# Two transformer blocks with dual attention branches, gated merges, SwiGLU and RMSNorm

A Trainium2 kernel in Tile, and a series of changes to it. Each change is traced through the code, then its result is given.

The kernel carries 256 tokens as two 128-row tiles `x[0]` and `x[1]` through two blocks, each a pair of attention branches joined by `merge` and followed by `ffn`, and ends in a normalised store. `weights` loads a weight block into a `raw` tile and splits it into a high and a low F32R part, and `feat` and `tok` form each of their products from three matmul passes into PSUM banks. The PE runs in written order under `tc.manual_schedule`, while the other engines may reorder ready work except where `keep_in_program_order` pins it. Tiles share slots by tag: 8 `ps` banks, 3 `raw`, 4 each of `wh` and `wl`, 3 `sil`, 2 each of `acth` and `actl`, and idle activation slots such as `gate0`, `soft` and `qk` hold weights while no activation needs them. Data dependencies and slot releases, turned into semaphores when the kernel is built, order everything else.

## The inputs

The reference program's inputs, by name, type and shape:

~~~text
x: float32 [1, 256, 1024]
pre_mix_w: float32 [1, 1024]
w_in: float32 [1, 1024, 5120]
b_gate: float32 [1, 2048]
lambda_q1: float32 [1, 64]
lambda_k1: float32 [1, 64]
lambda_q2: float32 [1, 64]
lambda_k2: float32 [1, 64]
subln_w: float32 [1, 128]
rpb: float32 [1, 8, 15, 31]
w_branch_a: float32 [1, 512, 1024]
w_branch_b: float32 [1, 512, 1024]
w_out: float32 [1, 1024, 1024]
post_mix_w: float32 [1, 1024]
pre_ffn_w: float32 [1, 1024]
w_gate: float32 [1, 1024, 2816]
w_up: float32 [1, 1024, 2816]
w_down: float32 [1, 2816, 1024]
post_ffn_w: float32 [1, 1024]
positions_2: int32 [1, 256]
ln_mix_2: float32 [1, 1024]
w_in_2: float32 [1, 1024, 4272]
mla_norm_cq_2: float32 [1, 384]
mla_w_uq_2: float32 [1, 384, 768]
mla_norm_ckv_2: float32 [1, 256]
mla_w_ukv_2: float32 [1, 256, 1024]
mla_w_o_2: float32 [1, 512, 1024]
gla_w_gate2_2: float32 [1, 16, 256]
gla_b_gate_2: float32 [1, 256]
gla_norm_2: float32 [1, 128]
gla_w_o_2: float32 [1, 512, 1024]
w_out_2: float32 [1, 1024, 1024]
ln_ffn_2: float32 [1, 1024]
ffn_w_gate_2: float32 [1, 1024, 2816]
ffn_w_up_2: float32 [1, 1024, 2816]
ffn_w_down_2: float32 [1, 2816, 1024]
final_norm_2: float32 [1024]
~~~

## The kernel

This version passes the check below. Parts that the changes do not touch are left out, as marked.

~~~python
from contextlib import ExitStack
import numpy as np
import concourse.bass as bass
import concourse.tile as tile
from concourse import mybir
from concourse.masks import make_identity
F32 = mybir.dt.float32
F32R = mybir.dt.float32r
BF16 = mybir.dt.bfloat16
I32 = mybir.dt.int32
U8 = mybir.dt.uint8
AF = mybir.ActivationFunctionType
ALU = mybir.AluOpType
AX = mybir.AxisListType
P = 128
D = 1024
S = 256
KD = D // P
EPS = 1e-6
NEG = -1e30
NFF = 11
P2 = 100
PR = 100
CH = 2048
LEVELS = (32, 16, 8, 4, 2, 1)
INV_FREQ = (
# ... lines 27 to 57 left out
def body(tc, I, out, probe=None):
    nc = tc.nc
    V, A, G, T = nc.vector, nc.scalar, nc.gpsimd, nc.tensor
    ctx = ExitStack()
    with ctx:
        cst = ctx.enter_context(tc.tile_pool(name="cst", bufs=1))
        wp = ctx.enter_context(tc.tile_pool(name="wp", bufs=3))
        sb = ctx.enter_context(tc.tile_pool(name="sb", bufs=1))
        sm = ctx.enter_context(tc.tile_pool(name="sm", bufs=4))
        pp = ctx.enter_context(tc.tile_pool(name="pp", bufs=8, space=bass.MemoryType.PSUM))
        ctx.enter_context(tc.manual_schedule(engines={mybir.EngineType.PE}))
        uid = [0]
        def nm(s):
            uid[0] += 1
            return f"{s}_{uid[0]}"
        def bank():
            return pp.tile([P, 512], F32, tag="ps", name=nm("ps"))
        def acc():
            return bank(), bank()
        def small(shape, dt=F32):
            return sm.tile(list(shape), dt, tag=f"s{shape[-1]}_{len(shape)}", name=nm("s"), bufs=12 if shape[-1] == 1 else 6)
        def const(name, shape, dt=F32, bcast=False):
            t = cst.tile(list(shape), dt, tag=name, name=name)
            G.dma_start(out=t, in_=I[name].to_broadcast(list(shape)) if bcast else I[name])
            return t
        norm_w = {}
        def load_norm(name, src, eng=G):
            w = sb.tile([P, D], F32, tag="normw", name=nm("normw"), bufs=2)
            eng.dma_start(out=w, in_=src.to_broadcast([P, D]))
            norm_w[name] = w
        x = []
        for t in range(2):
            x.append(sb.tile([P, D], F32, tag="x", name=nm("x"), bufs=2))
        def load_x(t):
            for c in range(0, D, 512):
                nc.sync.dma_start(out=x[t][:, c:c + 512], in_=I["x"][0, t * P:(t + 1) * P, c:c + 512])
        load_x(0)
        load_norm("pre_mix", I["pre_mix_w"], nc.sync)
        one = cst.tile([P, 1], F32, tag="one", name="one")
        G.memset(one, 1.0)
        eps = cst.tile([P, 1], F32, tag="eps", name="eps")
        G.memset(eps, EPS)
        ident = cst.tile([P, P], F32, tag="ident", name="ident")
        make_identity(nc, ident)
        rows = cst.tile([32, P], F32, tag="rows", name="rows")
# ... lines 103 to 111 left out
        cols = cst.tile([P, 32], F32, tag="cols", name="cols")
        halfcols = cst.tile([P, 32], F32, tag="halfcols", name="halfcols")
        subln = cst.tile([P, 1], F32, tag="subln", name="subln")
        def col(name, k=0):
            c = col_of[name] + k
            return cols[:, c:c + 1]
        def make_cols():
            cp = bank()
            T.transpose(cp[:, :32], rows, ident[:32, :32])
            V.tensor_copy(cols, cp[:, :32])
            V.tensor_scalar(out=halfcols, in0=cols, scalar1=0.5, scalar2=None, op0=ALU.mult)
            V.tensor_scalar(out=subln, in0=col("subln_w"), scalar1=1.0 - (0.8 - 0.6), scalar2=None, op0=ALU.mult)
        dist = const("c_dist", [P, 2, S])
        colmask = const("c_colmask", [P, 64])
        lv = sb.tile([P, 4, 64], F32, tag="ropet", name="lv")
        for i, name in enumerate(("lambda_q1", "lambda_k1", "lambda_q2", "lambda_k2")):
            G.dma_start(out=lv[:, i, :], in_=I[name].to_broadcast([P, 64]))
        neglam = cst.tile([P, 1], F32, tag="neglam", name="neglam")
        def make_lambda():
            lprod = cst.tile([P, 2, 64], F32, tag="lprod", name="lprod")
            lsum = cst.tile([P, 2], F32, tag="lsum", name="lsum")
            lexp = cst.tile([P, 2], F32, tag="lexp", name="lexp")
# ... lines 134 to 142 left out
        for hd, (tag, bufs) in enumerate([("at", 3)] * 3 + [("sog", 2)] * 2 + [("gq", 1), ("gk", 1), ("bc", 1)]):
            bias = sb.tile([P, 6, 64], F32, tag=tag, name=nm("nab"), bufs=bufs)
# ... lines 145 to 151 left out
        rope_c = cst.tile([P, 2, 32], F32, tag="rope_c", name="rope_c")
        rope_s = cst.tile([P, 2, 32], F32, tag="rope_s", name="rope_s")
        levels = cst.tile([P, 8, P], U8, tag="levels", name="levels")
        late = {}
        def load_second():
            late["causal"] = const("c_causal", [P, S])
            late["inv"] = const("c_inv", [P, 16], bcast=True)
            late["pos"] = cst.tile([P, 2], I32, tag="pos", name="pos")
            G.dma_start(out=late["pos"], in_=I["positions_2"].rearrange("o (t p) -> p (o t)", p=P))
            late["w2"] = cst.tile([16, S], F32, tag="w2", name="w2")
            G.dma_start(out=late["w2"], in_=I["gla_w_gate2_2"][0])
            late["levels"] = sb.tile([P, 8 * P], F32, tag="xn", name="levels_f", bufs=2)
            G.dma_start(out=late["levels"], in_=I["c_levels"])
        def make_second():
            tc.keep_in_program_order(V.tensor_copy(levels.rearrange("p l i -> p (l i)"), late["levels"]))
            posf = cst.tile([P, 2], F32, tag="posf", name="posf")
            tc.keep_in_program_order(V.tensor_copy(posf, late["pos"]))
            halfpi = cst.tile([P, 1], F32, tag="halfpi", name="halfpi")
            G.memset(halfpi, float(np.pi / 2))
            ang = cst.tile([P, 2, 16], F32, tag="ang", name="ang")
            turns = cst.tile([P, 2, 16], F32, tag="turns", name="turns")
            step = cst.tile([P, 2, 16], F32, tag="step", name="step")
# ... lines 174 to 179 left out
            for i in range(4):
                if i < 3:
                    e = np.floor(np.log2(rest)) - 7
                    part = float(np.floor(rest / 2.0 ** e) * 2.0 ** e)
                else:
                    part = float(np.float32(rest))
                rest -= part
                V.tensor_scalar(out=step, in0=turns, scalar1=part, scalar2=None, op0=ALU.mult)
                V.tensor_tensor(ang, ang, step, op=ALU.subtract)
            pi32 = float(np.nextafter(np.float32(np.pi), np.float32(0)))
            V.tensor_scalar(out=ang, in0=ang, scalar1=pi32, scalar2=-pi32, op0=ALU.min, op1=ALU.max)
            A.activation(out=rope_s[:, :, 16:32], in_=ang, func=AF.Sin)
            V.tensor_scalar(out=rope_s[:, :, 0:16], in0=rope_s[:, :, 16:32], scalar1=-1.0, scalar2=None, op0=ALU.mult)
            A.activation(out=step, in_=ang, func=AF.Abs)
            A.activation(out=rope_c[:, :, 0:16], in_=step, func=AF.Sin, scale=-1.0, bias=halfpi)
            V.tensor_copy(rope_c[:, :, 16:32], rope_c[:, :, 0:16])
        def weights(w, r0, nk, c0, n, cut, slots=None, by=None, pin=False, apart=False):
            hi_op, lo_eng = by or (A.copy, V)
            kept = tc.keep_in_program_order if pin else lambda i: i
            raw = wp.tile([P, CH], F32, tag="raw", name=nm("raw"), bufs=3)
            rv = raw[:, :nk * n].rearrange("p (k c) -> p k c", k=nk)
            ld = nk // 2 if apart else nk
            for k in range(0, nk, ld):
                nc.sync.dma_start(out=rv[:, k:k + ld, :], in_=w[0, r0 + k * P:r0 + (k + ld) * P, c0:c0 + n].rearrange(
                    "(k p) c -> p k c", p=P))
            if slots == "misc":
                tags = (("at", 3),) * 3 + (("sog", 2),) * 2 + (("gq", 1), ("gk", 1), ("bc", 1))
                rooms = [sb.tile([P, 512], F32R, tag=tag, name=nm("wm"), bufs=bufs) for tag, bufs in tags]
                for j in range(4):
                    rp = raw[:, j * 512:(j + 1) * 512]
                    kept(hi_op(rooms[j], rp))
                    kept(lo_eng.tensor_tensor(out=rooms[4 + j], in0=rp, in1=rooms[j].bitcast(F32), op=ALU.subtract))
                return lambda e, i, c, width: rooms[4 * e + 2 * i + c // 512]
            parts = []
            step = (nk + 1) // 2 if cut == "k" else n // 2 if cut == "c" else nk
            for o in range(0, n if cut == "c" else nk, step):
                if cut == "c":
                    rp = rv[:, :, o:o + step]
                else:
                    rp = rv[:, o:min(o + step, nk), :]
                kp, np_ = rp.shape[1], rp.shape[2]
                slot = slots[len(parts)] if slots else "w"
                if slot == "w":
                    pr = [wp.tile([P, CH // 2], F32R, tag=f"w{e}", name=nm(f"w{e}"), bufs=4) for e in "hl"]
                elif slot == "qk":
                    pr = [sb.tile([P, CH // 2], F32R, tag="qk", name=nm(f"w{e}"), bufs=4) for e in "hl"]
                else:
                    both = sb.tile([P, 2, CH // 2], F32R, tag=slot, name=nm("wb"), bufs=2 if slot == "soft" else 1)
                    pr = [both[:, 0], both[:, 1]]
                pr = [q[:, :kp * np_].rearrange("p (k c) -> p k c", k=kp) for q in pr]
                kept(hi_op(pr[0], rp))
                kept(lo_eng.tensor_tensor(out=pr[1], in0=rp, in1=pr[0].bitcast(F32), op=ALU.subtract))
                parts.append(pr)
            def get(e, i, c, width):
                if cut == "c":
                    return parts[c // step][e][:, i, c % step:c % step + width]
                return parts[i // step][e][:, i % step, c:c + width]
            return get
        def split(dst, src, sl, scale=None):
            hi, lo = dst
            if scale is None:
                A.copy(sl(hi), src)
                V.tensor_tensor(sl(lo), src, sl(hi).bitcast(F32), op=ALU.subtract)
            else:
                A.activation(out=sl(hi), in_=src, func=AF.Copy, scale=scale)
                V.scalar_tensor_tensor(out=sl(lo), in0=src, scalar=scale, in1=sl(hi).bitcast(F32),
                                       op0=ALU.mult, op1=ALU.subtract)
        def pair(k, tag, bufs=1, both=False):
            if both:
                t = sb.tile([P, 2, k, S], F32R, tag=tag, name=nm(tag), bufs=bufs)
                return t[:, 0], t[:, 1]
            one_tag = bufs > 2
            return tuple(sb.tile([P, k, S], F32R, tag=tag if one_tag else tag + e, name=nm(tag), bufs=bufs) for e in "hl")
        def passes(ks):
            return [(i, k, 0, b) for i, k in ks for b in range(2)] + [(i, k, 1, 0) for i, k in ks]
        def feat(o, w, c, x, ks, first=True, last=True):
            n = 0
            for i, k, a, b in passes(ks):
                T.matmul(o, w(a, i, c, P), x[b][:, k, :],
                         start=first and n == 0, stop=last and n == 3 * len(ks) - 1)
                n += 1
        def tok(o, x, t, w, c, n, ks, first=True, last=True):
            m = 0
            for i, k, a, b in passes(ks):
                T.matmul(o, x[a][:, k, t * P:(t + 1) * P], w(b, i, c, n),
                             start=first and m == 0, stop=last and m == 3 * len(ks) - 1)
                m += 1
        kk = [(k, k) for k in range(KD)]
        def newton(sd, vm):
            r0, q, r = small([P, 1]), small([P, 1]), small([P, 1])
            V.reciprocal(r0, sd)
            V.scalar_tensor_tensor(out=q, in0=r0, scalar=r0, in1=vm, op0=ALU.mult, op1=ALU.mult)
            V.scalar_tensor_tensor(out=r, in0=q, scalar=1.5, in1=r0, op0=ALU.add, op1=ALU.mult)
            return r
        def rstd_row(src, n):
            ss, sd, vm = small([P, 1]), small([P, 1]), small([P, 1])
            scr = sb.tile([P, 512], BF16, tag="scr", name=nm("scr"), bufs=1)
            A.activation(out=scr[:, :n], in_=src, func=AF.Square, accum_out=ss)
            A.activation(out=sd, in_=ss, func=AF.Sqrt, scale=1.0 / n, bias=eps)
            V.tensor_scalar(out=vm, in0=ss, scalar1=-0.5 / n, scalar2=-0.5 * EPS, op0=ALU.mult, op1=ALU.add)
            return newton(sd, vm)
        def square_sums(ss, src, width, n):
            scr = sb.tile([P, width, n], F32, tag="scr", name=nm("scr"), bufs=1)
            A.activation(out=scr.rearrange("p h e -> p (h e)"), in_=src, func=AF.Square)
            V.tensor_reduce(out=ss, in_=scr, op=ALU.add, axis=AX.X)
        def rsqrt(ss, width, n):
            v = small([P, width])
            V.tensor_scalar(out=v, in0=ss, scalar1=1.0 / n, scalar2=EPS, op0=ALU.mult, op1=ALU.add)
            y = small([P, width])
            g = small([P, width], I32)
            V.tensor_scalar(out=g, in0=v.bitcast(I32), scalar1=1, scalar2=None, op0=ALU.logical_shift_right)
            V.tensor_scalar(out=y.bitcast(I32), in0=g, scalar1=-1.0, scalar2=float(0x5F3759DF), op0=ALU.mult, op1=ALU.add)
            V.tensor_scalar(out=v, in0=v, scalar1=-0.5, scalar2=None, op0=ALU.mult)
            for _ in range(3):
                q = small([P, width])
                V.tensor_tensor(q, y, y, op=ALU.mult)
                V.tensor_tensor(q, q, v, op=ALU.mult)
                z = small([P, width])
                V.scalar_tensor_tensor(out=z, in0=q, scalar=1.5, in1=y, op0=ALU.add, op1=ALU.mult)
                y = z
            return y
        def transposed(srcs, t, dst, k0, scale=None, part=P, cuts=False):
            step = 2 if cuts else len(srcs)
            for o in range(0, len(srcs), step):
                b = bank()
                n = min(step, len(srcs) - o)
                for j in range(n):
                    T.transpose(b[:part, j * P:(j + 1) * P], srcs[o + j], ident)
                split(dst, b[:part, :n * P].rearrange("p (j q) -> p j q", j=n),
                      lambda d: d[:part, k0 + o:k0 + o + n, t * P:(t + 1) * P], scale)
        def scaled_rstd(dst, src, w, n):
            sa, sc = small([P, 1]), small([P, 1])
            b0, bm, vm = small([P, 1]), small([P, 1]), small([P, 1])
            sd = small([P, 1])
            for a, acc_ in zip(src, (sa, sc)):
                scr = sb.tile([P, 512], BF16, tag="scr", name=nm("scr"), bufs=1)
                A.activation(out=scr, in_=a, func=AF.Square, accum_out=acc_)
            V.tensor_tensor(dst[0], src[0], w[0], op=ALU.mult)
            V.tensor_scalar(out=b0, in0=sa, scalar1=1.0 / n, scalar2=EPS, op0=ALU.mult, op1=ALU.add)
            V.tensor_scalar(out=bm, in0=sa, scalar1=-0.5 / n, scalar2=-0.5 * EPS, op0=ALU.mult, op1=ALU.add)
            V.tensor_tensor(dst[1], src[1], w[1], op=ALU.mult)
            A.activation(out=sd, in_=sc, func=AF.Sqrt, scale=1.0 / n, bias=b0)
            V.scalar_tensor_tensor(out=vm, in0=sc, scalar=-0.5 / n, in1=bm, op0=ALU.mult, op1=ALU.add)
            return newton(sd, vm)
        def halves(a):
            return [a[:, 0:512], a[:, 512:1024]]
        def norm_to(xt, w, t, dst):
            xn = sb.tile([P, D], F32, tag="xn", name=nm("xn"), bufs=2)
            r = scaled_rstd(halves(xn), halves(xt), halves(w), D)
            for g, a in enumerate(halves(xn)):
                V.tensor_scalar(out=a, in0=a, scalar1=r, scalar2=None, op0=ALU.mult)
                transposed([a[:, j * P:(j + 1) * P] for j in range(4)], t, dst, 4 * g, cuts=g == 0)
        def first_norm(xt, w, t, dst):
            sa, sc, b0, sd, ss, vm = (small([P, 1]) for _ in range(6))
            for a, acc_ in zip(halves(xt), (sa, sc)):
                scr = sb.tile([P, 512], BF16, tag="scr", name=nm("scr"), bufs=1)
                A.activation(out=scr, in_=a, func=AF.Square, accum_out=acc_)
            V.tensor_scalar(out=b0, in0=sa, scalar1=1.0 / D, scalar2=EPS, op0=ALU.mult, op1=ALU.add)
            A.activation(out=sd, in_=sc, func=AF.Sqrt, scale=1.0 / D, bias=b0)
            V.tensor_scalar(out=vm, in0=sc, scalar1=1.0 / D, scalar2=b0, op0=ALU.mult, op1=ALU.add)
            V.tensor_scalar(out=vm, in0=vm, scalar1=-0.5, scalar2=None, op0=ALU.mult)
            r = newton(sd, vm)
            xn = sb.tile([P, D], F32, tag="xn", name=nm("xn"), bufs=2)
            for g, (a, b, c) in enumerate(zip(halves(xn), halves(xt), halves(w))):
                V.scalar_tensor_tensor(out=a, in0=b, scalar=r, in1=c, op0=ALU.mult, op1=ALU.mult)
                transposed([a[:, j * P:(j + 1) * P] for j in range(4)], t, dst, 4 * g, cuts=g == 0)
        def add_normed(o, w, xt):
            on = sb.tile([P, D], F32, tag="xn", name=nm("xn"), bufs=2)
            r = scaled_rstd(halves(on), o, halves(w), D)
            for a, b in zip(halves(on), halves(xt)):
                V.scalar_tensor_tensor(out=b, in0=a, scalar=r, in1=b, op0=ALU.mult, op1=ALU.add)
            return xt
        def add_plain(o, xt):
            for g, b in enumerate(halves(xt)):
                V.tensor_tensor(b, o[g], b, op=ALU.add)
            return xt
        root = cst.tile([P, 1], F32, tag="root", name="root")
        def ready_root(after):
            A.activation(out=root, in_=after, func=AF.Square)
            A.activation(out=root, in_=root, func=AF.Sqrt)
        def down(accs, x, w, first, last, tiles=(0, 1)):
            for t in tiles:
                for h in range(2):
                    tok(accs[t][h], x, t, w, h * 512, 512, [(0, 0), (1, 1)], first, last)
        DOWN_SLOTS = (("gate0", "gate1"), ("soft", "soft"), ("qk", "qk"))
        def finish(accs, pend):
            n = len(pend) - 1
            order = [(0, h, i) for i in range(n + 1) for h in range(2)] + [(1, 0, 0), (1, 1, 0)]
            order += [(1, h, i) for h in range(2) for i in range(1, n + 1)]
            for t, h, i in order:
                a, d = pend[i]
                tok(accs[t][h], a, t, d, h * 512, 512, [(0, 0), (1, 1)], False, i == n)
        BY = ((A.copy, V), (A.copy, G))
        BX = ((A.copy, V), (V.tensor_copy, G))
        def start_weights(w, c0, n):
            return [weights(w, 512 * q, 4, c0, n, "k", by=BX[q], pin=True) for q in range(2)]
        def next_weights(w, c0, n):
            return [weights(w, 512 * q, 4, c0, n, "k", (s, s), by=BY[q], pin=True)
                    for q, s in enumerate(("qk", "soft"))]
        def ffn(prep, wg, wu, wd, hooks={}):
            h = pair(KD, "h")
            accs = []
            ah = sb.tile([P, 4, S], F32R, tag="va", name=nm("ah"))
            al = sb.tile([P, 4, S], F32R, tag="vb", name=nm("al"))
            g = start_weights(wg, 0, 512)
            def down_weights(i):
                return weights(wd, i * S, 2, 0, D, "k", "misc" if i == NFF - 1 else DOWN_SLOTS[i % 3], pin=i < 2)
# ... lines 387 to 395 left out
            for gb, ub in gu:
                sil = sb.tile([P, 512], F32, tag="sil", name=nm("sil"), bufs=3)
# ... lines 398 to 401 left out
            for i in range(2, NFF):
# ... lines 403 to 405 left out
                u = weights(wu, 0, KD, i * S, S, "c")
                gb, ub = bank(), bank()
                for o, w in ((gb, g), (ub, u)):
                    for c in range(2):
                        feat(o[:, c * S:(c + 1) * S], w, c * P, h, kk)
                    if i == 2 and o is gb:
                        for t in range(2):
                            transposed([sils[t][:, j * P:(j + 1) * P] for j in range(4)], t, (ah, al), 0)
                if i < NFF - 2:
                    if not accs:
                        accs = [acc(), acc()]
                    for a, j in pend:
                        down(accs, a, down_weights(j), first=j == 0, last=False)
                    pend = []
                sil = sb.tile([P, 512], F32, tag="sil", name=nm("sil"), bufs=3)
                with tc.high_priority(offset=P2):
                    A.activation(out=sil, in_=gb, func=AF.Silu)
                    V.tensor_tensor(sil, sil, ub, op=ALU.mult)
                if i == NFF - 3:
                    a = (sb.tile([P, 2, S], F32R, tag="va", name=nm("ah")), sb.tile([P, 2, S], F32R, tag="vb", name=nm("al")))
                else:
                    a = pair(2, "act", bufs=2)
                with tc.high_priority(offset=P2):
                    split(a, sil.rearrange("p (k q) -> p k q", k=2), lambda d: d)
                pend.append((a, i))
            ready_root(a[0].bitcast(F32)[:, 0, 0:1])
            finish(accs, [(a, down_weights(j)) for a, j in pend])
            return accs
        pool_of_work = []
        def fill(n):
            while n and pool_of_work:
                try:
                    next(pool_of_work[0])
                    n -= 1
                except StopIteration:
                    pool_of_work.pop(0)
        def proj_feat(w, c0, n, x, evac):
            ahead = weights(w, 0, KD, c0, S, "c")
            for c in range(c0, c0 + n, S):
                wt = ahead
                if c + S < c0 + n:
                    ahead = weights(w, 0, KD, c + S, S, "c")
                b = bank()
                for j in range(2):
                    feat(b[:, j * S:(j + 1) * S], wt, j * P, x, kk)
                    if j == 1:
                        evac((c - c0) // P, b)
                    yield
        def proj_tok(w, c0, n, x, accs, half):
            for g in range(2):
                wt = weights(w, 4 * P * g, 4, c0, n, "k")
                for t in range(2):
                    tok(accs[t][half][:, :n], x, t, wt, 0, n, [(i, 4 * g + i) for i in range(4)],
                        first=g == 0, last=g == 1)
                    yield
        def run(gen):
            for _ in gen:
                pass
        A.activation(out=root, in_=one, func=AF.Sqrt)
        w_in = I["w_in"]
        h = pair(KD, "h")
        accv = [[bank(), None], [bank(), None]]
        wv = [weights(w_in, 0, 4, 1024, 512, "k", apart=True)]
        load_x(1)
        wv.append(weights(w_in, 512, 4, 1024, 512, "k", apart=True))
        for t in range(2):
            first_norm(x[t], norm_w["pre_mix"], t, h)
            for q in range(2):
                tok(accv[t][0], h, t, wv[q], 0, 512, [(i, 4 * q + i) for i in range(4)], q == 0, q == 1)
        if probe:
            probe("h", h[0].bitcast(F32)); probe("h_l", h[1].bitcast(F32))
        qk = {}
        for name in ("qa", "ka", "qb", "kb"):
            qk[name] = sb.tile([P, 4, S], F32, tag="qk", name=name, bufs=4)
        slopes = [2.0 ** (-2.0 * (i + 1)) for i in range(4)]
        def evac_qa(c, b):
            for j in range(2):
                V.tensor_scalar(out=qk["qa"][:, c + j, :], in0=b[:, j * S:(j + 1) * S],
                                scalar1=0.125 / slopes[c + j], scalar2=None, op0=ALU.mult)
        def evac_to(name, scale):
            def f(c, b):
                V.tensor_scalar(out=qk[name][:, c:c + 2, :], in0=b.rearrange("p (k q) -> p k q", k=2),
                                scalar1=scale, scalar2=None, op0=ALU.mult)
            return f
# ... lines 490 to 495 left out
        va = sb.tile([P, 2, 512], F32, tag="va", name="va")
        vb = sb.tile([P, 2, 512], F32, tag="vb", name="vb")
# ... lines 498 to 500 left out
        slope_t = cst.tile([P, 4, 2], F32, tag="slope_t", name="slope_t")
# ... lines 502 to 504 left out
        def diff_scores(t):
            e = sb.tile([P, 4, 2, S], F32, tag="soft", name=nm("soft"), bufs=2)
# ... lines 507 to 534 left out
        def blocks(srcs):
            b = bank()
            for j, s in enumerate(srcs):
                T.transpose(b[:, j * P:(j + 1) * P], s, ident)
            pt = sb.tile([P, 512], F32, tag="pt", name=nm("pt"), bufs=3)
            A.copy(pt, b)
            return pt
        def diff_values(t):
# ... lines 543 to 552 left out
            on = sb.tile([P, 4, P], F32, tag="on", name=nm("on"), bufs=2)
# ... lines 554 to 561 left out
        def near_scores(heads):
            if not eb:
                for _ in range(2):
                    eb.append(sb.tile([P, 8, S], F32, tag="soft", name=nm("soft"), bufs=2))
# ... lines 566 to 589 left out
        def values(e, r, nkt, v):
# ... lines 591 to 593 left out
            def step(hg):
                pts[hg] = blocks([e[:, (4 * hg + j) // nkt, (4 * hg + j) % nkt * P:((4 * hg + j) % nkt + 1) * P]
                                  for j in range(4)])
            def use(hg):
                for j in range(4):
                    hd, kt = (4 * hg + j) // nkt, (4 * hg + j) % nkt
                    T.matmul(o[:, hd * 64:(hd + 1) * 64], pts[hg][:, j * P:(j + 1) * P],
                             v(kt, hd), start=kt == 0, stop=kt == nkt - 1)
# ... lines 602 to 610 left out
            on = sb.tile([P, 4, P], F32, tag="on", name=nm("on"), bufs=2)
# ... lines 612 to 614 left out
        def spread(on, t, y, scale=None):
            transposed([on[:, j, :] for j in range(4)], t, y, 0, scale)
        gates = [sb.tile([P, KD, S], F32, tag=f"gate{i}", name=f"gate{i}") for i in range(2)]
        def evac_gate(i, bias, gates):
            k0 = col_of["b_gate"] + i * KD
            def f(c, b):
                if bias:
                    for j in range(2):
                        A.activation(out=gates[i][:, c + j, :], in_=b[:, j * S:(j + 1) * S], func=AF.Tanh,
                                     scale=0.5, bias=halfcols[:, k0 + c + j:k0 + c + j + 1])
                else:
                    A.activation(out=gates[i][:, c:c + 2, :], in_=b.rearrange("p (k q) -> p k q", k=2),
                                 func=AF.Tanh, scale=0.5)
            return f
# ... lines 629 to 665 left out
        def merge(wa, wb, wo, xa, xb, gates):
            accs = []
            k4 = [(k, k) for k in range(4)]
            pend = []
            ahead = [weights(w, 0, 4, 0, 512, "c") for w in (wa, wb)]
            for cc in range(2):
                a, bw = ahead
                for pr in range(2):
                    ab, bb = bank(), bank()
                    k = 4 * cc + 2 * pr
                    m = []
                    for i, (o, w, y) in enumerate(((ab, a, xa), (bb, bw, xb))):
                        for j in range(2):
                            feat(o[:, j * S:(j + 1) * S], w, (2 * pr + j) * P, y, k4)
                        if k == 0:
                            ahead[i] = weights((wa, wb)[i], 0, 4, 512, 512, "c")
                        mi = sb.tile([P, 512], F32, tag="sil", name=nm("mg"), bufs=3)
                        with tc.high_priority(offset=P2):
                            V.scalar_tensor_tensor(out=mi, in0=gates[i][:, k:k + 2, :].rearrange("p k q -> p (k q)"),
                                                   scalar=1.0, in1=o, op0=ALU.add, op1=ALU.mult)
                        m.append(mi)
                    mp = pair(2, "act", bufs=2) if k < 6 else (
                        sb.tile([P, 2, S], F32R, tag="va", name=nm("ah")), sb.tile([P, 2, S], F32R, tag="vb", name=nm("al")))
                    with tc.high_priority(offset=P2):
                        V.tensor_tensor(m[0], m[0], m[1], op=ALU.add)
                        split(mp, m[0].rearrange("p (k q) -> p k q", k=2), lambda d: d, 0.5)
                    if k == 2:
                        ready_root(m[0][:, 0:1])
                    if k == 4:
                        accs = [acc(), acc()]
                        down(accs, *pend.pop(0), first=True, last=False)
                    slots = {4: "misc", 6: ("gate0", "gate1")}.get(k, ("soft", "soft"))
                    pend.append((mp, weights(wo, k * P, 2, 0, D, "k", slots, pin=k == 6)))
            finish(accs, pend)
            return accs
        accs = merge(I["w_branch_a"], I["w_branch_b"], I["w_out"], ya, yb, gates)
        load_norm("pre_ffn", I["pre_ffn_w"])
        def after_mix(t, h):
            with tc.high_priority(offset=PR):
                add_normed(accs[t], norm_w["post_mix"], x[t])
                norm_to(x[t], norm_w["pre_ffn"], t, h)
            if probe:
                probe(f"x1_{t}", x[t])
        accs2 = ffn(after_mix, I["w_gate"], I["w_up"], I["w_down"], {3: load_second, 5: make_second})
        load_norm("post_ffn", I["post_ffn_w"])
        load_norm("ln_mix", I["ln_mix_2"])
        w_in = I["w_in_2"]
        h = pair(KD, "h")
        accc = []
        wq = start_weights(w_in, 0, 384)
        for t in range(2):
            with tc.high_priority(offset=PR):
                add_normed(accs2[t], norm_w["post_ffn"], x[t])
                norm_to(x[t], norm_w["ln_mix"], t, h)
            if probe:
                probe(f"x2_{t}", x[t])
            accc.append(acc())
            if not t:
                wk = next_weights(w_in, 384, 288)
            for half, n, w in ((0, 384, wq), (1, 288, wk)):
                for q in range(2):
                    tok(accc[t][half][:, :n], h, t, w[q], 0, n, [(i, 4 * q + i) for i in range(4)], q == 0, q == 1)
        cqT = pair(3, "gate0", both=True)
        ckvT = pair(2, "gate1", both=True)
        kr = cst.tile([P, 2, 32], F32, tag="kr", name="kr")
        krt = cst.tile([P, 2, 32], F32, tag="krt", name="krt")
        def rope(dst, tmp, src, t, heads):
            ct = rope_c[:, t, :].unsqueeze(1).to_broadcast([P, heads, 32])
            s1 = rope_s[:, t, 0:16].unsqueeze(1).to_broadcast([P, heads, 16])
            s2 = rope_s[:, t, 16:32].unsqueeze(1).to_broadcast([P, heads, 16])
            V.tensor_tensor(tmp, src, ct, op=ALU.mult)
            V.tensor_tensor(dst[:, :, 0:16], src[:, :, 16:32], s1, op=ALU.mult)
            V.tensor_tensor(dst[:, :, 16:32], src[:, :, 0:16], s2, op=ALU.mult)
            V.tensor_tensor(dst, dst, tmp, op=ALU.add)
        gq = sb.tile([P, 2, S], F32, tag="gq", name="gq")
        gk = sb.tile([P, 2, S], F32, tag="gk", name="gk")
        def evac_g(dst, scale):
            def f(c, b):
                V.tensor_scalar(out=dst.rearrange("p k q -> p (k q)"), in0=b, scalar1=scale, scalar2=None, op0=ALU.mult)
            return f
        gates = [sb.tile([P, KD, S], F32, tag=f"gate{i}", name=f"gate2{i}") for i in range(2)]
# ... lines 747 to 750 left out
        def low_rank(t):
            cs = sb.tile([P, D], F32, tag="xn", name=nm("xn"), bufs=2)
            r = rstd_row(accc[t][0][:, :384], 384)
            V.tensor_scalar(out=cs[:, :384], in0=accc[t][0][:, :384], scalar1=r, scalar2=None, op0=ALU.mult)
            r = rstd_row(accc[t][1][:, :256], 256)
            V.tensor_scalar(out=cs[:, 384:640], in0=accc[t][1][:, :256], scalar1=r, scalar2=None, op0=ALU.mult)
            return cs
        def low_rank_T(t, cs):
            for dst, name, n, c0 in ((cqT, "mla_norm_cq_2", 3, 0), (ckvT, "mla_norm_ckv_2", 2, 384)):
                b = bank()
                for k in range(n):
                    T.transpose(b[:, k * P:(k + 1) * P], cs[:, c0 + k * P:c0 + (k + 1) * P], ident)
                for k in range(n):
                    split(dst, b[:, k * P:(k + 1) * P], lambda d: d[:, k, t * P:(t + 1) * P], col(name, k))
        with tc.high_priority(offset=PR):
            cs = [low_rank(t) for t in range(2)]
        fill(2)
        low_rank_T(0, cs[0])
        fill(1)
        low_rank_T(1, cs[1])
        for t in range(2):
            rope(kr[:, t:t + 1, :], krt[:, t:t + 1, :], accc[t][1][:, 256:288].unsqueeze(1), t, 1)
        fill(1)
        qc = sb.tile([P, 2, 8, 96], F32, tag="soft", name="qc", bufs=2)
        kc = sb.tile([P, 2, 8, 96], F32, tag="soft", name="kc", bufs=2)
        vc = sb.tile([P, 2, 8, 64], F32, tag="va", name="vc")
        for g in range(2):
            wt = weights(I["mla_w_uq_2"], 0, 3, g * 384, 384, "k")
            for t in range(2):
                b = bank()
# ... lines 781 to 783 left out
                tmp = sb.tile([P, 4, 32], F32, tag="ropet", name=nm("ropet"))
# ... lines 785 to 797 left out
        glr = cst.tile([P, 2, 16], F32, tag="glr", name="glr")
# ... lines 799 to 801 left out
        sog = [sb.tile([P, 512], F32, tag="sog", name=nm("sog"), bufs=2) for _ in range(2)]
# ... lines 803 to 806 left out
        qT = [sb.tile([P, 4, S], F32, tag="qk", name=nm("qT"), bufs=4) for _ in range(2)]
        kT = [sb.tile([P, 4, S], F32, tag="qk", name=nm("kT"), bufs=4) for _ in range(2)]
        def heads_T(t):
            for src, dst in ((qc[:, t], qT), (kc[:, t], kT)):
                for g in range(2):
                    b = bank()
                    for j in range(4):
                        T.transpose(b[:96, j * P:(j + 1) * P], src[:, 4 * g + j, :], ident)
                    (A.copy if g else V.tensor_copy)(dst[g][:96, :, t * P:(t + 1) * P],
                                                     b[:96, :].rearrange("p (j q) -> p j q", j=4))
# ... lines 817 to 820 left out
        glrT = cst.tile([16, S], F32, tag="glrT", name="glrT")
# ... lines 822 to 826 left out
        za = sb.tile([P, 2, S], F32, tag="sil", name="za", bufs=3)
        zn = sb.tile([P, 2, S], F32, tag="sil", name="zn", bufs=3)
# ... lines 829 to 833 left out
        A.activation(out=za, in_=za, func=AF.Ln, bias=one)
        V.tensor_tensor(zn, zn, za, op=ALU.subtract)
        bc = sb.tile([P, 2, S], F32, tag="bc", name="bc")
        scanm = sb.tile([P, 8, 64], F32, tag="sil", name="scanm", bufs=3)
        G.memset(scanm, 1.0)
        G.memset(scanm[:, :, 0:1], 0.0)
        V.tensor_tensor_scan(out=bc.rearrange("p k q -> p (k q)"), data0=scanm.rearrange("p c e -> p (c e)"),
                             data1=zn.rearrange("p k q -> p (k q)"), initial=0.0, op0=ALU.mult, op1=ALU.add)
        if probe:
            probe("bc", bc)
        proj_g = [[bank()], [bank()]]
        run(proj_tok(w_in, 1184, 512, h, proj_g, 0))
        vg = sb.tile([P, 2, 512], F32, tag="vb", name="vg")
        for t in range(2):
            A.copy(vg[:, t, :], proj_g[t][0])
        em, rm = [], []
        scale = 96.0 ** -0.5
        def latent_scores(t):
            nk = (t + 1) * P
            e = sb.tile([P, 8, nk], F32, tag="soft", name=nm("soft"), bufs=2)
            m = small([P, 8])
            for hp in range(4):
                b = bank()
                for j in range(2):
                    hd = 2 * hp + j
                    T.matmul(b[:, j * nk:(j + 1) * nk], qT[hd // 4][:96, hd % 4, t * P:(t + 1) * P],
                             kT[hd // 4][:96, hd % 4, :nk], start=True, stop=True)
                for j in range(2):
                    hd = 2 * hp + j
                    V.tensor_tensor_reduce(out=e[:, hd, :], in0=b[:, j * nk:(j + 1) * nk],
                                           in1=late["causal"][:, S - nk:], scale=1.0, scalar=-3e38,
                                           op0=ALU.add, op1=ALU.max, accum_out=m[:, hd:hd + 1])
            em.append(e)
            rm.append(exps(e, m, scale))
        ITAU = 1.0 / 16.0
        shp = "p k q -> p (k q)"
        at = [sb.tile([P, 4, P], F32, tag="at", name=nm("at"), bufs=3) for _ in range(2)]
# ... lines 871 to 873 left out
        last = sb.tile([P, 2, 4, 64], F32, tag="lastd", name="lastd")
        def fac():
            return sb.tile([P, 2, S], F32, tag="sil", name=nm("fac"), bufs=3)
        def mix_tile():
            return sb.tile([P, 2, S], F32, tag="acth", name=nm("mt"), bufs=2)
        def gram(left, right, pr):
            b = bank()
            ps = slice(pr * 64, (pr + 1) * 64)
# ... lines 882 to 902 left out
        def level(H, m):
            for pr in range(2):
                bw = gram(m, m, pr) if H else gram(gk, gq, pr)
                li = (64,) + LEVELS + (0,)
                V.copy_predicated(at[pr], levels[:, li.index(H), :].unsqueeze(1).to_broadcast([P, 4, P]), bw)
# ... lines 908 to 919 left out
        def across_scores(m):
            ao = sb.tile([P, 4, P], F32, tag="at", name=nm("at"), bufs=3)
# ... lines 922 to 961 left out
        for t in range(2):
            o = bank()
            for hd in range(4):
                vh = slice(hd * P, (hd + 1) * P)
                if t:
                    T.matmul(o[:, vh], ao[:, 2 * (hd % 2) + hd // 2, :], vg[:, 0, vh], start=True, stop=False)
                T.matmul(o[:, vh], at[hd % 2][:, 2 * t + hd // 2, :], vg[:, t, vh], start=t == 0, stop=True)
            square_sums(ss[:, 4 * t:4 * t + 4], o, 4, P)
            on = sb.tile([P, 4, P], F32, tag="on", name=nm("on"), bufs=2)
            V.tensor_tensor(on.rearrange("p h e -> p (h e)"), o, sog[t], op=ALU.mult)
            gl.append(on)
        with tc.high_priority(offset=PR):
            r = rsqrt(ss, 8, P)
            for t in range(2):
                V.tensor_tensor(gl[t], gl[t], r[:, 4 * t:4 * t + 4].unsqueeze(2).to_broadcast([P, 4, P]), op=ALU.mult)
        fill(2)
        for t in range(2):
            spread(gl[t], t, yb, halfcols[:, col_of["gla_norm_2"]:col_of["gla_norm_2"] + 1])
            fill(1)
        fill(99)
        if probe:
            probe("ya2", ya[0].bitcast(F32)); probe("ya2_l", ya[1].bitcast(F32))
            probe("yb2", yb[0].bitcast(F32)); probe("yb2_l", yb[1].bitcast(F32))
        load_norm("ln_ffn", I["ln_ffn_2"])
        load_norm("final", I["final_norm_2"])
        accs3 = merge(I["mla_w_o_2"], I["gla_w_o_2"], I["w_out_2"], ya, yb, gates)
        def after_mix_2(t, h):
            with tc.high_priority(offset=PR):
                add_plain(accs3[t], x[t])
                norm_to(x[t], norm_w["ln_ffn"], t, h)
            if probe:
                probe(f"x3_{t}", x[t])
        accs4 = ffn(after_mix_2, I["ffn_w_gate_2"], I["ffn_w_up_2"], I["ffn_w_down_2"])
        for t in range(2):
            add_plain(accs4[t], x[t])
            y = sb.tile([P, D], F32, tag="xn", name=nm("xn"), bufs=2)
            r = scaled_rstd(halves(y), halves(x[t]), halves(norm_w["final"]), D)
            for g, a in enumerate(halves(y)):
                V.tensor_scalar(out=a, in0=a, scalar1=r, scalar2=None, op0=ALU.mult)
                nc.sync.dma_start(out=out[0, t * P:(t + 1) * P, g * 512:(g + 1) * 512], in_=a)
_OUTS = [((1, 256, 1024), "float32")]
def arrays_of(inputs):
    arrays = {}
    for name, a in inputs.items():
        a = np.asarray(a)
        if name == "positions_2":
            a = np.ascontiguousarray(a, dtype=np.int32)
        elif name == "rpb":
            name, a = "rpb_r", np.ascontiguousarray(a[0, :, :, ::-1])
        elif name == "final_norm_2":
            a = a.reshape(1, -1)
        arrays[name] = np.ascontiguousarray(a)
    arrays.update(constants())
    return arrays
def kernel(**inputs):
# ... lines 1017 to 1020 left out
    for name, a in arrays_of(inputs).items():
        arrays[f"in_{name}_dram"] = a
        aps[name] = nc.dram_tensor(f"in_{name}_dram", a.shape, mybir.dt.from_np(a.dtype), kind="ExternalInput").ap()
    shape, dtype = _OUTS[0]
    out = nc.dram_tensor("out_0_dram", shape, mybir.dt.from_np(np.dtype(dtype)), kind="ExternalOutput").ap()
# ... lines 1026 to 1030 left out
~~~

## The check

Each version is built for the chip and then run in the instruction-level simulator with its race detector on. The run must end, and the outputs must be finite and agree with the reference within bounds. A version can fail by a data race (a PSUM bank conflict among them), a semaphore race, a deadlock, NaN or inf, wrong values, a read of memory that it has not written, or a refusal by the build. The simulator fills memory that was never written with NaN and refuses most reads of bytes that still belong to an earlier tile. Tile gives a tile its slot at its first write; tiles of one tag take their slots in the order in which the code first writes them, while other ready work may be reordered; a deadlock over slots is found when the kernel is built.

## Change 1, to the kernel above

~~~diff
--- before.py
+++ after.py
@@ -20,6 +20,8 @@
 NEG = -1e30
 NFF = 11
 P2 = 100
+WARM = 50
+ORD = 1
 PR = 100
 CH = 2048
 LEVELS = (32, 16, 8, 4, 2, 1)
@@ -193,12 +195,12 @@
             A.activation(out=step, in_=ang, func=AF.Abs)
             A.activation(out=rope_c[:, :, 0:16], in_=step, func=AF.Sin, scale=-1.0, bias=halfpi)
             V.tensor_copy(rope_c[:, :, 16:32], rope_c[:, :, 0:16])
-        def weights(w, r0, nk, c0, n, cut, slots=None, by=None, pin=False, apart=False):
+        def weights(w, r0, nk, c0, n, cut, slots=None, by=None, pin=False, later=None):
             hi_op, lo_eng = by or (A.copy, V)
             kept = tc.keep_in_program_order if pin else lambda i: i
             raw = wp.tile([P, CH], F32, tag="raw", name=nm("raw"), bufs=3)
             rv = raw[:, :nk * n].rearrange("p (k c) -> p k c", k=nk)
-            ld = nk // 2 if apart else nk
+            ld = nk // 2 if later is not None else nk
             for k in range(0, nk, ld):
                 nc.sync.dma_start(out=rv[:, k:k + ld, :], in_=w[0, r0 + k * P:r0 + (k + ld) * P, c0:c0 + n].rearrange(
                     "(k p) c -> p k c", p=P))
@@ -227,8 +229,13 @@
                     both = sb.tile([P, 2, CH // 2], F32R, tag=slot, name=nm("wb"), bufs=2 if slot == "soft" else 1)
                     pr = [both[:, 0], both[:, 1]]
                 pr = [q[:, :kp * np_].rearrange("p (k c) -> p k c", k=kp) for q in pr]
-                kept(hi_op(pr[0], rp))
-                kept(lo_eng.tensor_tensor(out=pr[1], in0=rp, in1=pr[0].bitcast(F32), op=ALU.subtract))
+                def parted(pr=pr, rp=rp):
+                    kept(hi_op(pr[0], rp))
+                    kept(lo_eng.tensor_tensor(out=pr[1], in0=rp, in1=pr[0].bitcast(F32), op=ALU.subtract))
+                if later is None:
+                    parted()
+                else:
+                    later.append(parted)
                 parts.append(pr)
             def get(e, i, c, width):
                 if cut == "c":
@@ -329,7 +336,7 @@
             for g, a in enumerate(halves(xn)):
                 V.tensor_scalar(out=a, in0=a, scalar1=r, scalar2=None, op0=ALU.mult)
                 transposed([a[:, j * P:(j + 1) * P] for j in range(4)], t, dst, 4 * g, cuts=g == 0)
-        def first_norm(xt, w, t, dst):
+        def first_norm(xt, w):
             sa, sc, b0, sd, ss, vm = (small([P, 1]) for _ in range(6))
             for a, acc_ in zip(halves(xt), (sa, sc)):
                 scr = sb.tile([P, 512], BF16, tag="scr", name=nm("scr"), bufs=1)
@@ -340,9 +347,9 @@
             V.tensor_scalar(out=vm, in0=vm, scalar1=-0.5, scalar2=None, op0=ALU.mult)
             r = newton(sd, vm)
             xn = sb.tile([P, D], F32, tag="xn", name=nm("xn"), bufs=2)
-            for g, (a, b, c) in enumerate(zip(halves(xn), halves(xt), halves(w))):
+            for a, b, c in zip(halves(xn), halves(xt), halves(w)):
                 V.scalar_tensor_tensor(out=a, in0=b, scalar=r, in1=c, op0=ALU.mult, op1=ALU.mult)
-                transposed([a[:, j * P:(j + 1) * P] for j in range(4)], t, dst, 4 * g, cuts=g == 0)
+            return xn
         def add_normed(o, w, xt):
             on = sb.tile([P, D], F32, tag="xn", name=nm("xn"), bufs=2)
             r = scaled_rstd(halves(on), o, halves(w), D)
@@ -461,17 +468,35 @@
         def run(gen):
             for _ in gen:
                 pass
-        A.activation(out=root, in_=one, func=AF.Sqrt)
         w_in = I["w_in"]
         h = pair(KD, "h")
+        warm = bank()
+        for _ in range(WARM):
+            T.transpose(warm[:, :P], ident, ident)
         accv = [[bank(), None], [bank(), None]]
-        wv = [weights(w_in, 0, 4, 1024, 512, "k", apart=True)]
-        load_x(1)
-        wv.append(weights(w_in, 512, 4, 1024, 512, "k", apart=True))
-        for t in range(2):
-            first_norm(x[t], norm_w["pre_mix"], t, h)
-            for q in range(2):
-                tok(accv[t][0], h, t, wv[q], 0, 512, [(i, 4 * q + i) for i in range(4)], q == 0, q == 1)
+        with tc.manual_schedule(engines={mybir.EngineType.Activation, mybir.EngineType.DVE}):
+            A.activation(out=root, in_=one, func=AF.Sqrt)
+            splits = []
+            wv = [weights(w_in, 0, 4, 1024, 512, "k", later=splits)]
+            load_x(1)
+            wv.append(weights(w_in, 512, 4, 1024, 512, "k", later=splits))
+            for t in range(2):
+                xn = first_norm(x[t], norm_w["pre_mix"])
+                if not t:
+                    splits.pop(0)()
+                for g in range(2):
+                    transposed([xn[:, (4 * g + j) * P:(4 * g + j + 1) * P] for j in range(4)], t, h, 4 * g, cuts=g == 0)
+                if not t:
+                    splits.pop(0)()
+                for q in range(2):
+                    tok(accv[t][0], h, t, wv[q], 0, 512, [(i, 4 * q + i) for i in range(4)], q == 0, q == 1)
+                if not t and ORD:
+                    for f in splits:
+                        f()
+                    splits = []
+            if splits:
+                    for f in splits:
+                        f()
         if probe:
             probe("h", h[0].bitcast(F32)); probe("h_l", h[1].bitcast(F32))
         qk = {}
~~~

The change puts fifty transposes of `ident` into `warm` ahead of the first projection, runs that section with Activation and DVE in written order, and defers the splits of `wv` into `splits`. Two things are to be checked: whether the Activation and DVE order lets every instruction get its inputs and slots, and whether each part of `wv[1]` is written before a `tok` matmul reads it.

Through t = 0 Activation issues the Sqrt of `one`, the Squares and Sqrt of `first_norm`, one deferred `A.copy`, the copies out of the transposes, and then the other three deferred copies; DVE does its part of these steps in the same order, and t = 1 repeats `first_norm` and the copies out of the transposes. Each of these reads a DMA load, a constant, or a result written above it. The section's `ps` tiles are `warm`, two in `accv` and three per token tile in `transposed`, nine against eight banks, and `warm` is finished after its fiftieth transpose. `first_norm` with `newton` writes eight `[P, 1]` tiles against 12 slots, all read before the next call. This place holds.

With `cut` "k" and `nk` 4, `step` is 2, so each `weights` call appends two `parted` functions and `splits` holds four. At t = 0 the two `splits.pop(0)()` calls run only the pair of `wv[0]`. The `q` loop then calls `tok` with `wv[1]`, whose first matmul reads `parts[0][0]`, a `wh` tile. Its writer is the third function, run under `if not t and ORD`, below that loop.

No write precedes the read, so nothing makes the PE wait for one; the late write is ordered behind it instead. The matmul reads unwritten memory. A chip would multiply leftover bytes.

Verdict: it reads memory that it has not written, or goes out of bounds.

Result: the version read memory that it had not written, or went out of bounds.

~~~text
RuntimeError: Attempt to read data for sbuf tensor wh_24_216 (id: 41) accessed memory that's uninitialized
~~~

## Change 2, to the kernel above

~~~diff
--- before.py
+++ after.py
@@ -20,6 +20,8 @@
 NEG = -1e30
 NFF = 11
 P2 = 100
+WARM = 30
+ORD = 1
 PR = 100
 CH = 2048
 LEVELS = (32, 16, 8, 4, 2, 1)
@@ -193,12 +195,12 @@
             A.activation(out=step, in_=ang, func=AF.Abs)
             A.activation(out=rope_c[:, :, 0:16], in_=step, func=AF.Sin, scale=-1.0, bias=halfpi)
             V.tensor_copy(rope_c[:, :, 16:32], rope_c[:, :, 0:16])
-        def weights(w, r0, nk, c0, n, cut, slots=None, by=None, pin=False, apart=False):
+        def weights(w, r0, nk, c0, n, cut, slots=None, by=None, pin=False, later=None):
             hi_op, lo_eng = by or (A.copy, V)
             kept = tc.keep_in_program_order if pin else lambda i: i
             raw = wp.tile([P, CH], F32, tag="raw", name=nm("raw"), bufs=3)
             rv = raw[:, :nk * n].rearrange("p (k c) -> p k c", k=nk)
-            ld = nk // 2 if apart else nk
+            ld = nk // 2 if later is not None else nk
             for k in range(0, nk, ld):
                 nc.sync.dma_start(out=rv[:, k:k + ld, :], in_=w[0, r0 + k * P:r0 + (k + ld) * P, c0:c0 + n].rearrange(
                     "(k p) c -> p k c", p=P))
@@ -227,8 +229,13 @@
                     both = sb.tile([P, 2, CH // 2], F32R, tag=slot, name=nm("wb"), bufs=2 if slot == "soft" else 1)
                     pr = [both[:, 0], both[:, 1]]
                 pr = [q[:, :kp * np_].rearrange("p (k c) -> p k c", k=kp) for q in pr]
-                kept(hi_op(pr[0], rp))
-                kept(lo_eng.tensor_tensor(out=pr[1], in0=rp, in1=pr[0].bitcast(F32), op=ALU.subtract))
+                def parted(pr=pr, rp=rp):
+                    kept(hi_op(pr[0], rp))
+                    kept(lo_eng.tensor_tensor(out=pr[1], in0=rp, in1=pr[0].bitcast(F32), op=ALU.subtract))
+                if later is None:
+                    parted()
+                else:
+                    later.append(parted)
                 parts.append(pr)
             def get(e, i, c, width):
                 if cut == "c":
@@ -329,7 +336,7 @@
             for g, a in enumerate(halves(xn)):
                 V.tensor_scalar(out=a, in0=a, scalar1=r, scalar2=None, op0=ALU.mult)
                 transposed([a[:, j * P:(j + 1) * P] for j in range(4)], t, dst, 4 * g, cuts=g == 0)
-        def first_norm(xt, w, t, dst):
+        def first_norm(xt, w):
             sa, sc, b0, sd, ss, vm = (small([P, 1]) for _ in range(6))
             for a, acc_ in zip(halves(xt), (sa, sc)):
                 scr = sb.tile([P, 512], BF16, tag="scr", name=nm("scr"), bufs=1)
@@ -340,9 +347,9 @@
             V.tensor_scalar(out=vm, in0=vm, scalar1=-0.5, scalar2=None, op0=ALU.mult)
             r = newton(sd, vm)
             xn = sb.tile([P, D], F32, tag="xn", name=nm("xn"), bufs=2)
-            for g, (a, b, c) in enumerate(zip(halves(xn), halves(xt), halves(w))):
+            for a, b, c in zip(halves(xn), halves(xt), halves(w)):
                 V.scalar_tensor_tensor(out=a, in0=b, scalar=r, in1=c, op0=ALU.mult, op1=ALU.mult)
-                transposed([a[:, j * P:(j + 1) * P] for j in range(4)], t, dst, 4 * g, cuts=g == 0)
+            return xn
         def add_normed(o, w, xt):
             on = sb.tile([P, D], F32, tag="xn", name=nm("xn"), bufs=2)
             r = scaled_rstd(halves(on), o, halves(w), D)
@@ -461,17 +468,35 @@
         def run(gen):
             for _ in gen:
                 pass
-        A.activation(out=root, in_=one, func=AF.Sqrt)
         w_in = I["w_in"]
         h = pair(KD, "h")
+        warm = bank()
+        for _ in range(WARM):
+            T.transpose(warm[:, :P], ident, ident)
         accv = [[bank(), None], [bank(), None]]
-        wv = [weights(w_in, 0, 4, 1024, 512, "k", apart=True)]
-        load_x(1)
-        wv.append(weights(w_in, 512, 4, 1024, 512, "k", apart=True))
-        for t in range(2):
-            first_norm(x[t], norm_w["pre_mix"], t, h)
-            for q in range(2):
-                tok(accv[t][0], h, t, wv[q], 0, 512, [(i, 4 * q + i) for i in range(4)], q == 0, q == 1)
+        with tc.manual_schedule(engines={mybir.EngineType.Activation, mybir.EngineType.DVE}):
+            A.activation(out=root, in_=one, func=AF.Sqrt)
+            splits = []
+            wv = [weights(w_in, 0, 4, 1024, 512, "k", later=splits)]
+            load_x(1)
+            wv.append(weights(w_in, 512, 4, 1024, 512, "k", later=splits))
+            for t in range(2):
+                xn = first_norm(x[t], norm_w["pre_mix"])
+                if not t:
+                    splits.pop(0)()
+                for g in range(2):
+                    transposed([xn[:, (4 * g + j) * P:(4 * g + j + 1) * P] for j in range(4)], t, h, 4 * g, cuts=g == 0)
+                if not t:
+                    splits.pop(0)()
+                for q in range(2):
+                    tok(accv[t][0], h, t, wv[q], 0, 512, [(i, 4 * q + i) for i in range(4)], q == 0, q == 1)
+                if not t and ORD:
+                    for f in splits:
+                        f()
+                    splits = []
+            if splits:
+                    for f in splits:
+                        f()
         if probe:
             probe("h", h[0].bitcast(F32)); probe("h_l", h[1].bitcast(F32))
         qk = {}
~~~

The change adds thirty transposes of `ident` into `warm`, returns `xn` from `first_norm`, and places the `wv` splits by hand under a manual Activation and DVE order. Two things are to be checked: whether every `parted` call stands ahead of the `tok` calls that read its tiles, and whether `warm` gives back its `ps` bank so that later `bank()` tiles can be written.

Each `weights` call for `wv` has `nk` 4 and `step` 2, so `splits` receives four functions: two for `wv[0]`, then two for `wv[1]`. The first `splits.pop(0)()` follows `first_norm` and the second follows the transposes, which spends exactly the `wv[0]` pair. Next comes `for q in range(2)` at t = 0. With q = 1, `tok` issues 12 matmuls, each on a high or low part of `wv[1]`, beginning with `w(0, 0, 0, 512)`, the `wh` tile of its first part.

The `A.copy` that fills this tile is called by `f()` in `for f in splits`, after the `q` loop. A read does not wait for a write recorded after it, and the late write is ordered behind it, so the matmul runs first on memory nobody has written. Of the two calls with `wv[1]`, only the one at t = 1 sees filled tiles. On a chip `accv[0]` would take whatever bytes lay there.

`warm` is touched by thirty PE transposes and by no other engine in the printed section. Its bank is released after the thirtieth, ahead of the first projection matmul, so the ninth of the section's nine `ps` tiles can follow on eight banks.

Verdict: it reads memory that it has not written, or goes out of bounds.

Result: the version read memory that it had not written, or went out of bounds.

~~~text
RuntimeError: Attempt to read data for sbuf tensor wh_24_196 (id: 41) accessed memory that's uninitialized
~~~

## Change 3, to the kernel above

~~~diff
--- before.py
+++ after.py
@@ -425,8 +425,7 @@
                     a = (sb.tile([P, 2, S], F32R, tag="va", name=nm("ah")), sb.tile([P, 2, S], F32R, tag="vb", name=nm("al")))
                 else:
                     a = pair(2, "act", bufs=2)
-                with tc.high_priority(offset=P2):
-                    split(a, sil.rearrange("p (k q) -> p k q", k=2), lambda d: d)
+                split(a, sil.rearrange("p (k q) -> p k q", k=2), lambda d: d)
                 pend.append((a, i))
             ready_root(a[0].bitcast(F32)[:, 0, 0:1])
             finish(accs, [(a, down_weights(j)) for a, j in pend])
@@ -680,9 +679,8 @@
                         if k == 0:
                             ahead[i] = weights((wa, wb)[i], 0, 4, 512, 512, "c")
                         mi = sb.tile([P, 512], F32, tag="sil", name=nm("mg"), bufs=3)
-                        with tc.high_priority(offset=P2):
-                            V.scalar_tensor_tensor(out=mi, in0=gates[i][:, k:k + 2, :].rearrange("p k q -> p (k q)"),
-                                                   scalar=1.0, in1=o, op0=ALU.add, op1=ALU.mult)
+                        V.scalar_tensor_tensor(out=mi, in0=gates[i][:, k:k + 2, :].rearrange("p k q -> p (k q)"),
+                                               scalar=1.0, in1=o, op0=ALU.add, op1=ALU.mult)
                         m.append(mi)
                     mp = pair(2, "act", bufs=2) if k < 6 else (
                         sb.tile([P, 2, S], F32R, tag="va", name=nm("ah")), sb.tile([P, 2, S], F32R, tag="vb", name=nm("al")))
~~~

The change removes the raised priority from the activation `split` in the later loop of `ffn` and from the gate multiplication into `mi` in `merge`. Two things are to be checked: whether each `mi` can read `gates[i]` before pinned `weights` reuse `gate0` and `gate1`, and whether each `split` into `a` can run without waiting on `down_weights` copies that themselves wait for later PE work.

At k = 6 the `weights` call has `nk` 2 and `step` 1, so its two parts are first writes in `gate0` and `gate1`, tags of one buffer each. They wait for the release of `gates[i]`, which follows the `mi` reads at k = 0, 2, 4 and 6, all written above the pinned copies. If no other is free, the last `mi` takes the `sil` slot of `m[0]` from k = 4. That slot is freed by `split(mp, ...)`, which waits for the first `act` pair and so for `down` at k = 4. This `down` precedes the k = 6 `feat` calls on the PE and needs four banks beside `ab` and `bb`, six of eight. Nothing there waits on the gate copies, and priority only ranks ready work.

In `ffn`, the pair `a` of pass i (from 4 to 7) takes the `act` slots of pass i - 2, read by `down` in pass i - 1. Passes 9 and 10 take those of 6 and 7, read in passes 7 and 8; pass 8 uses `va` and `vb`. `DOWN_SLOTS` repeats every three, so for j from 3 to 9 the copies of `down_weights(j)` wait for their slots only on the matmuls of j - 3, in an earlier pass. Every wait of `split` ends in earlier PE work.

Verdict: it passes the check.

Result: the version passed the check.

## Change 4, to the kernel above

~~~diff
--- before.py
+++ after.py
@@ -686,9 +686,8 @@
                         m.append(mi)
                     mp = pair(2, "act", bufs=2) if k < 6 else (
                         sb.tile([P, 2, S], F32R, tag="va", name=nm("ah")), sb.tile([P, 2, S], F32R, tag="vb", name=nm("al")))
-                    with tc.high_priority(offset=P2):
-                        V.tensor_tensor(m[0], m[0], m[1], op=ALU.add)
-                        split(mp, m[0].rearrange("p (k q) -> p k q", k=2), lambda d: d, 0.5)
+                    V.tensor_tensor(m[0], m[0], m[1], op=ALU.add)
+                    split(mp, m[0].rearrange("p (k q) -> p k q", k=2), lambda d: d, 0.5)
                     if k == 2:
                         ready_root(m[0][:, 0:1])
                     if k == 4:
~~~

The change removes the raised priority from the addition of `m[1]` into `m[0]` and the `split` into `mp` in `merge`. Two things are to be checked: whether the three `sil` slots are released in time for each following `mi`, and whether no `weights` copy waiting for a `soft`, `misc` or gate slot can stand ahead of a `split` that the matmuls freeing that slot need.

`merge` writes eight `mi` tiles into three `sil` slots, two per value of k. The second of each pair is last read by the addition, the first by the addition, by `split` and, at k = 2, by `ready_root`. So the second `mi` at k = 2 waits at most for `split` of k = 0, and the second at k = 6 at most for `split` of k = 4. That one takes a third `act` pair on two slots and waits for `down` on the first pair. This `down` is written at k = 4, ahead of the k = 6 `feat` calls on the PE, and reads no `sil` tile. Each slot comes free.

The `wo` parts of k = 0 fill both `soft` slots, so the copies of k = 2 wait for that same `down`. It needs `mp` of k = 0, the `wo` copies of k = 0 and the second halves of `wa` and `wb`, all written above the waiting copies. Within `merge` only the k = 4 part uses the `misc` slots. The pinned gate copies at k = 6 wait for `mi` and `split` work written above them, and `mp` of k = 6 lies in `va` and `vb`. Without the offset the same waits remain, and none closes a circle.

Verdict: it passes the check.

Result: the version passed the check.
